# A change to a kernel

A Trainium2 kernel in raw Bass. Each change is traced through the code before it is run; then its result is given, and at the end why.

## The inputs

From the reference program:

~~~python
D_MODEL = 1024
BATCH = 1
SEQ = 512
DEPTH = 1
N_META = 16
BLOCK = 128
META_PAD = BLOCK - N_META
RET_HEADS = 4
RET_DK = D_MODEL // 8
RET_DV = D_MODEL // 4
DIFF_HEADS = 8
DIFF_HD = D_MODEL // 16
DIFF_VD = 2 * DIFF_HD
CONV_WIDTH = D_MODEL
CONV_K = 3
N_BRANCH = 3
BRANCH_W = D_MODEL
D_FF = 4 * D_MODEL
EPS = 1e-6
NEG_INF = -1e30
IN_WIDTHS = (RET_HEADS * RET_DK, RET_HEADS * RET_DK, RET_HEADS * RET_DV, RET_HEADS * RET_DV,
             2 * DIFF_HEADS * DIFF_HD, 2 * DIFF_HEADS * DIFF_HD, DIFF_HEADS * DIFF_VD,
             CONV_WIDTH, CONV_WIDTH, CONV_WIDTH, N_BRANCH * D_MODEL)
D_IN = sum(IN_WIDTHS)
CHUNK = 64
Q_BLOCK = 128
SB_HEADS = 8
SB_HEAD_DIM = 64
GLA_HEADS = 4
GLA_HEAD_DK = 128
GLA_HEAD_DV = 256
GATE_RANK = 16
GATE_TAU = 16.0
D_FF_2 = 2816
CONV_W = 3
N_BRANCHES = 2
SB_WIDTH = SB_HEADS * SB_HEAD_DIM
GLA_K_WIDTH = GLA_HEADS * GLA_HEAD_DK
GLA_V_WIDTH = GLA_HEADS * GLA_HEAD_DV
_drawn_inputs = setup_inputs
def setup_inputs(seed=0):
    out = dict(first_inputs(seed))
    for name, value in second_inputs(seed + 1).items():
        if name != "x":
            out[name + "_2"] = value
    return out
def setup_inputs(seed=0):
    import zlib
    import numpy as np
    out = dict(_drawn_inputs(seed))
    spreads = {}
    factors = {'diff_subln_w': 4.377,
     'gla_head_norm_2': 5.211,
     'norm_mix_post_2': 3.504,
     'norm_ffn_pre_2': 3.202,
     'conv_b_2': 5.115,
     'norm_ffn_post_2': 4.911}
    for name, (base, spread) in spreads.items():
        noise = np.random.default_rng([zlib.crc32(name.encode()), seed]).standard_normal(out[name].shape)
        drawn = base * np.exp(spread * noise) if base else spread * noise
        out[name] = __import__('jax').numpy.asarray(drawn.astype(out[name].dtype))
    for name, factor in factors.items():
        out[name] = (out[name] * factor).astype(out[name].dtype)
    return out
~~~

## The kernel

This version passes the check below. Parts that the changes do not touch are left out, as marked.

~~~python
from contextlib import ExitStack, contextmanager
from functools import partial
import numpy as np
import concourse.bass as bass
from concourse import mybir
F32 = mybir.dt.float32
F32R = mybir.dt.float32r
BF16 = mybir.dt.bfloat16
ALU = mybir.AluOpType
ACT = mybir.ActivationFunctionType
AX = mybir.AxisListType.X
P = 128
D = 1024
KC = D // P
NM = 16
SEQ = 512
T = NM + SEQ
HALF = T // 2
# ... lines 19 to 29 left out
COLS = {}
for _name, _n in (("norm1_w", 8), ("norm2_w", 8), ("final_norm_w", 8), ("diff_subln_w", 1), ("conv_w", 24),
                  ("norm_mix_pre_2", 8), ("gla_head_norm_2", 2), ("norm_mix_post_2", 8), ("norm_ffn_pre_2", 8),
                  ("norm_ffn_post_2", 8), ("conv_w_2", 3 * FT2), ("conv_b_2", FT2), ("b_gk_2", 4)):
# ... lines 34 to 39 stand in the diff
PHASES += [("sb_main", 20), ("sb_proj", 4), ("gla_lr", 1), ("gla_main", 24), ("gla_gates", 8),
           ("gla_proj", 8), ("w_o", 8)]
for _g, _n in enumerate(FFN2_GROUPS):
    PHASES += [(f"glu{_g}up", 2 * _n), (f"glu{_g}down", _n)]
START = {}
for _name, _n in PHASES:
    START[_name] = sum(p[1] for p in PHASES[:len(START)])
NSTRIP = sum(p[1] for p in PHASES)
def pos(base, k=0, i=0, step=2):
    return base + k + step * i, (base + k) // 2 + (step // 2) * i, (base + k) % 2
def flat(ap):
    return ap.rearrange("p a t -> p (a t)")
class Link:
    def __init__(self, eng, sem):
        self.eng, self.sem, self.base, self.n = eng, sem, 0, 0
# ... lines 55 to 60 left out
        before = self.base + self.n
# ... lines 62 to 66 left out
def first_then_loop(eng, count, body):
    body(0)
    with eng.Fori(1, count) as i:
        body(i)
def two(ap):
    return ap.rearrange("p (h t) -> p h t", h=2)
def build(nc, weights, cols, tables, consts, lam_rows, post_rows, x_t, meta2_t, wgk, gla_masks, res_dram,
          mrg_dram, out):
    ctx = ExitStack()
    with ctx:
        def sb(name, shape, dt=F32):
            return ctx.enter_context(nc.sbuf_tensor(name, shape, dt))
        def sem(name):
            return ctx.enter_context(nc.semaphore(name))
        def shared(name, shape):
            with nc.sbuf_tensor(name, shape, F32) as plain:
                pass
            return plain, sb(name + "_r", shape, F32R)
        xh, xl = sb("xh", [P, KC, T], F32R), sb("xl", [P, KC, T], F32R)
        bh, bl = sb("bh", [P, KC, T], F32R), sb("bl", [P, KC, T], F32R)
        wraw = sb("wraw", [P, 2, KC, P])
# ... lines 88 to 95 stand in the diff
        gate, gater = shared("gate", [P, T])
        rsq = sb("rsq", [P, T])
        wfw = sb("wfw", [P, KC])
        cst = sb("cst", [P, 4, P])
        ident, ones, ntri, nones = (cst[:, i, :] for i in range(4))
        col = sb("col", [P, NCOL])
        small = sb("small", [P, 8])
        stat = sb("stat", [P, 32])
        xrows, xrowsr = shared("xrows", [P, 5, T])
        glm = sb("glm", [P, 7, P // 2])
        sbmask = sb("sbmask", [P, 4 * P - 64], BF16)
        identb = sb("identb", [P, P], BF16)
# ... lines 108 to 113 stand in the diff
        SBW = SBA + SBB + SBC
        kkf = flat(kk)
        sbt = [kkf[:, SBW * e:SBW * e + SBW] for e in range(2)]
        sbr = [flat(kkr)[:, SBW * e:SBW * e + SBW] for e in range(2)]
        SBZ = 272 + 400 + 400
        sums = [[flat(r)[:, SBZ * e:SBZ * e + SBZ] for e in range(2)] for r in (xrows, xrowsr)]
# ... lines 120 to 153 left out
        w_loaded = [sem("w_loaded0"), sem("w_loaded1")]
        hi_done, lo_done = sem("hi_done"), sem("lo_done")
        mm_done = sem("mm_done")
        evicted = [sem("evicted0"), sem("evicted1")]
        in_ready, op_ready = sem("in_ready"), sem("op_ready")
# ... lines 159 to 166 left out
        sig_done, rsilu_done, u_scaled = sem("sig_done"), sem("rsilu_done"), sem("u_scaled")
        meta_scaled, meta_hi = sem("meta_scaled"), sem("meta_hi")
        r1_ready, s2_ready, r2_ready = sem("r1_ready"), sem("s2_ready"), sem("r2_ready")
# ... lines 170 to 175 stand in the diff
        centred, rsq_added, rsum_done, r_scaled = (sem(n) for n in ("centred", "rsq_added", "rsum_done", "r_scaled"))
        (dz_ready, ds_ready, dmax_ready, dp_ready, da_ready, dt_ready, dt_copied, do_ready, do_squared, do_summed,
         do_scaled) = (
# ... lines 179 to 186 left out
        const2_in, masks_made, pool_self = sem("const2_in"), sem("masks_made"), sem("pool_self")
# ... lines 188 to 208 left out
        def slot_ap(slot, n):
            return ps[:, 2 * slot, :] if n == SEQ else ps[:, 2 * slot:2 * slot + 2, 0:HALF]
# ... lines 211 to 234 left out
        def last_rows(b):
            return at[0:NM, b + 1, P * (b + 1) - NM:P * (b + 1)] if b < 3 else atm[0:NM, 0:NM]
        def query_blocks(s):
# ... lines 238 to 244 stand in the diff
        DSTRIP = START["diff_qkv"]
        def otile(h, v):
            return (4 + 2 * h + v) % 8
        def levels():
            return [(k, L, 0 if L <= NM // 2 else NM) for k, L in enumerate((64, 32, 16, 8, 4, 2, 1))]
# ... lines 250 to 254 left out
        def chunk(c):
            return (slice(0, NM), NM) if c == 0 else (slice(NM + P * (c - 1), NM + P * c), P)
        def by_token(r, t):
            return flat(r)[:, D * t:D * t + D]
        def by_bank(r, t, h):
            return flat(r)[:, D * t + SEQ * h:D * t + SEQ * h + SEQ]
        post_row, scr_rows = vt[:, 4, :], flat(res)
# ... lines 262 to 267 stand in the diff
        @block.sync
        def _(sp):
            def load(n, slot):
                sp.dma_start(wraw[:, slot], weights[bass.ds(n, 1)].rearrange("a p k n -> p (a k) n"))\
                    .then_inc(w_loaded[slot], 16)
            for q in range(4):
                sp.dma_start(res[:, 2 * q:2 * q + 2], x_t[:, 2 * q:2 * q + 2]).then_inc(x_in[q], 16)
# ... lines 275 to 281 stand in the diff
            if n_strips % 2:
                sp.wait_ge(lo_done, n_strips - 2)
                load(n_strips - 1, 0)
            for t in range(4):
                for h in range(2):
                    if t == 3 and h == 1:
                        continue
                    sp.wait_ge(out_ready[h], t + 1)
                    sp.dma_start(out[:, t, SEQ * h:SEQ * h + SEQ], by_bank(qq, t, h)).then_inc(stored, 16)
            sp.wait_ge(stored, 128)
        @block.scalar
        def _(act):
            link = Link(act, act_self)
            n_hi = n_sq = n_root = n_added = 0
            def table_set(number):
                act.add_instruction(mybir.InstLoadActFuncSet(name=nc.get_next_instruction_name(),
                                                             engine=mybir.EngineType.Activation,
                                                             act_func_set_id=number))
            def split_hi(n, half, slot):
                act.wait_ge(w_loaded[slot], 16 * half + 16)
                if not (isinstance(n, int) and n < 2):
                    act.wait_ge(mm_done, n - 1)
                nc.scalar.activation(wh[:, slot], wraw[:, slot], ACT.Copy).then_inc(hi_done, 1)
            def begin(n_half_slot, next_one):
                split_hi(*next_one)
                act.wait_ge(mm_done, n_half_slot[0] + 1)
            def hi_of(dst, src, scale=1.0):
                nc.scalar.activation(dst, src, ACT.Copy, scale=scale).then_inc(hf_hi, 1)
            def root(dst, src, scale, power=-0.5):
                nonlocal n_root
                n_root += 1
                nc.scalar.activation(dst, src, ACT.Ln, bias=small[:, 0:1], scale=scale).then_inc(ln_done, 1)
                act.wait_ge(ln_done, n_root)
                nc.scalar.activation(dst, dst, ACT.Exp, scale=power).then_inc(root_ready, 1)
# ... lines 316 to 321 left out
            for c in range(KC):
                act.wait_ge(x_in[c // 2], 16)
                hi_of(xh[:, c, :], res[:, c, :], wcol("norm1_w", c))
                if c == 0:
                    act.wait_ge(w_loaded[0], 16)
                    nc.scalar.activation(wh[:, 0, 0:2], wraw[:, 0, 0:2], ACT.Copy).then_inc(first_hi, 1)
                if c == 1:
                    nc.scalar.activation(wh[:, 0, 2:KC], wraw[:, 0, 2:KC], ACT.Copy).then_inc(hi_done, 1)
            n_hi += KC
            split_hi(1, 0, 1)
            for c in range(KC):
                nc.scalar.activation(qq[:, c, :], res[:, c, :], ACT.Square).then_inc(row_squared, 1)
# ... lines 334 to 351 left out
            def gates_out(B, n, ahead=False):
                nonlocal n_sig
                table_set(SIGMOID)
                def gate_and_branch(i):
                    p0, p1, p2 = pos(B, 0, i), pos(B, 1, i), pos(B, 2, i)
# ... lines 357 to 359 left out
                    act.wait_ge(evicted[p0[2]], p0[1] + 1)
# ... lines 361 to 363 left out
            def splits(B, count):
                with act.Fori(0, count // 2) as i:
                    for j in range(2):
                        split_hi(*pos(B, j + 1, i))
            def splits_and_root(B, src, n, dst, early=False):
                nonlocal n_sq, n_added
                tok = slice(T - n, T)
                split_hi(*pos(B, 1))
                split_hi(*pos(B, 2))
                for c in range(KC):
                    number, half, slot = pos(B, c)
# ... lines 375 to 391 left out
            def parts_of_rows(B, parts):
                split_hi(*pos(B, 1))
                split_hi(*pos(B, 2))
                for c in range(KC):
                    _, half, slot = pos(B, c)
# ... lines 397 to 441 left out
            for i in range(-3, N_DIFF + 6):
# ... lines 443 to 445 left out
                if 2 <= i < N_DIFF + 2:
# ... lines 447 to 457 left out
                    else:
# ... lines 459 to 461 left out
                        nc.scalar.activation(last_rows(b), ps[0:NM, 5, P - NM:P], ACT.Copy).then_inc(dt_copied, 1)
                if 0 <= i < N_DIFF:
# ... lines 464 to 468 left out
                    for e, (b, off) in enumerate(query_blocks(s)):
                        for m in range(2):
                            k = 2 * e + m
                            p = prob[i % 2][m][:, off:off + NM + P * (b + 1)]
                            last = nc.scalar.activation(p, p, ACT.Exp, bias=stat[:, c + 4 + k:c + 5 + k],
                                                        scale=DHD ** -0.5, accum_out=stat[:, c + 8 + k:c + 9 + k])
                    last.then_inc(dp_ready, 1)
                h, step = divmod(i, 3)
                if step == 1 and 0 <= h < DH:
# ... lines 478 to 480 left out
                    nc.scalar.activation(vt[0:NM, 4, P * h:P * h + P], ps[0:NM, 5, 2 * P:3 * P], ACT.Copy).then_inc(vt_done, 1)
                h, step = divmod(i - 5, 3)
                if step == 0 and 0 <= h < DH:
                    act.wait_ge(do_ready, h + 1)
                    if h >= 2:
                        act.wait_ge(op_ready, 2 * KC + h - 1)
                    nc.scalar.activation(dout[h % 2], ps[:, 6, :], ACT.Copy)
                    nc.scalar.activation(dsq[h % 2], ps[:, 6, :], ACT.Square).then_inc(do_squared, 1)
                    if h == DH - 1:
                        act.dma_start(res[:], x_t).then_inc(res_in, 16)
# ... lines 491 to 502 left out
            for c in range(KC + 1):
                if c < KC:
                    nc.scalar.activation(kk[:, c, NM:T], kk[:, c, NM:T], ACT.Sigmoid).then_inc(dg_ready, 1)
# ... lines 506 to 512 left out
            def ffn_input(c):
                hi_of(bh[:, c, NM:T], res[:, c, NM:T], wcol("norm2_w", c))
                nc.scalar.activation(qq[:, c, NM:T], res[:, c, NM:T], ACT.Square).then_inc(row_squared, 1)
            parts_of_rows(START["w_out"], ffn_input)
            n_hi += KC
# ... lines 518 to 540 stand in the diff
                    act.wait_ge(meta_scaled, 1)
                    nc.scalar.activation(bh[:, :, 0:NM], mscaled.rearrange("p (c t) -> p c t", c=KC), ACT.Copy)\
                        .then_inc(meta_hi, 1)
            def mix_input(c):
                hi_of(bh[:, c, NM:T], res[:, c, NM:T], wfw[:, c:c + 1])
# ... lines 546 to 568 left out
            def stick_hi(p, e):
# ... lines 570 to 572 left out
                nc.scalar.activation(sum2_hi[e], sums[0][e][:, P:272], ACT.Copy).then_inc(shi_done, 1)
# ... lines 574 to 578 left out
            for i in range(-3, 18):
# ... lines 580 to 585 left out
                if s == 0 and 0 <= p < SBP:
# ... lines 587 to 589 left out
                    nc.scalar.activation(vt[:, 4, P * p:P * p + P], ps[:, 6, 0:P], ACT.Copy).then_inc(vt_done, 1)
                if s == 0 and 1 <= p <= SBP:
                    act.wait_ge(so_ready, p)
                    nc.scalar.activation(xh[:, p - 1, NM:T], ps[:, 2, :], ACT.Copy)
                    nc.scalar.activation(xh[:, p - 1, 0:NM], ps[:, 5, 0:NM], ACT.Copy).then_inc(so_hi, 1)
# ... lines 595 to 644 left out
            for i in range(-6, 27):
# ... lines 646 to 652 left out
                if -1 <= i < 15:
                    C = chunk((i + 1) % 4)[1]
# ... lines 655 to 807 left out
        def _(dve):
# ... lines 809 to 811 left out
            def split_lo(n, half, slot):
                dve.wait_ge(hi_done, n + 1)
                nc.vector.tensor_tensor(wl[:, slot], wraw[:, slot], wh[:, slot].bitcast(F32), ALU.subtract)\
                    .then_inc(lo_done, 1)
            def begin(this, next_one):
                split_lo(*next_one)
                dve.wait_ge(mm_done, this[0] + 1)
# ... lines 819 to 1116 left out
            def gated_sum(B, gates, done, n, dst):
                tok = slice(T - n, T)
                for c in range(KC + 1):
                    if c < KC:
                        p0 = pos(B, c)
                        begin(p0, pos(B, c + 1))
                        dve.wait_ge(dg_ready, done + c + 1)
                        nc.vector.tensor_tensor(row(tmp[:, c % 2], n), slot_ap(p0[2], n), row(gates[c], n), ALU.mult)\
                            .then_inc(evicted[p0[2]], 1)
                        dve.wait_ge(evicted[p0[2]], p0[1] + 1)
                        m = mrg[:, c, tok]
                        nc.vector.tensor_tensor(m, m, tmp[:, c % 2, tok], ALU.add).then_inc(mrg_ready, 1)
                    if c:
                        lo_of(dst[1][:, c - 1, tok], mrg[:, c - 1, tok], dst[0][:, c - 1, tok], in_ready, n_hi + c)
# ... lines 1131 to 1171 stand in the diff
                    nc.vector.tensor_tensor(m3, res[:, :, 0:NM],
                                            wcols("norm_mix_pre_2").unsqueeze(2).to_broadcast([P, KC, NM]), ALU.mult)\
                        .then_inc(meta_scaled, 1)
                    dve.wait_ge(meta_hi, 1)
                    link(nc.vector.tensor_tensor(bl[:, :, 0:NM], m3, bh[:, :, 0:NM].bitcast(F32), ALU.subtract))
# ... lines 1177 to 1193 left out
            def sb_evict(j):
                n = SM + j
                dve.wait_ge(mm_done, n + 1)
                src = slot_ap(n % 2, T) if j < 3 else lone_ap(n, T) if j < 16 else wide_ap(n)
                dst = two(sb_target(j))
# ... lines 1199 to 1204 left out
            def sb_evict_half(j, k):
                n = SM + j
                tok = slice(HALF * k, HALF * k + HALF)
# ... lines 1208 to 1211 left out
                else:
                    dve.wait_ge(mm_done, n + 1)
# ... lines 1214 to 1436 left out
            for g, n_g in enumerate(FFN2_GROUPS):
# ... lines 1438 to 1486 left out
                for t in range(4):
                    if t < 3:
                        dve.wait_ge(tile_done, 3 * g + t + 1)
                    else:
                        dve.wait_ge(mm_done, B + n_g)
# ... lines 1492 to 1531 left out
        def _(pe):
            n_sq = n_added = 0
            def strip(p, src, n, chunks=range(KC), ready=None, alone=False, between={},
                      bank=None, free=False):
                number, half, slot = p
                hi, lo = (xh, xl) if src == "x" else (bh, bl)
                pe.wait_ge(lo_done if ready is not None else hi_done, number + 1)
                if not free and not (isinstance(half, int) and half == 0) and not (isinstance(number, int) and number == 2):
                    pe.wait_ge(evicted[slot], half)
                if bank is None:
                    bank = 2 * slot if not alone else number % 2 if n == SEQ else 0
                rows = [(slice(NM, T), ps[:, bank, :])] if n == SEQ else \
                    [(slice(HALF * k, HALF * k + HALF), ps[:, bank + k, 0:HALF]) for k in range(2)]
                passes = ((wh, hi), (wh, lo), (wl, hi))
                steps = [(c, *p) for c in chunks for p in passes] if ready is not None else \
                    [(c, *p) for p in passes for c in chunks]
                for k, (c, w, a) in enumerate(steps):
# ... lines 1549 to 1555 stand in the diff
                    if (k + 1) % 3 == 0 and k // 3 in between:
                        between[k // 3]()
                last.then_inc(mm_done, 1)
            def glu_sums():
                pe.wait_ge(sums_ready, 4)
                for q in range(2):
                    last = nc.tensor.matmul(ps[:, 4 + q, 0:HALF], ones, qq[:, 0, HALF * q:HALF * q + HALF], start=True,
                                            stop=True)
                last.then_inc(sums_done, 1)
            def two_strips(B, ready):
                up, gt = pos(B, 0), pos(B, 1)
                for number, half, slot in (up, gt):
                    pe.wait_ge(lo_done, number + 1)
                    pe.wait_ge(evicted[slot], half)
                def product(p, c, w, a):
                    for k in range(2 if p is up else 1):
                        o, tok = (ps[:, 2 * p[2] + k, 0:HALF], slice(HALF * k, HALF * k + HALF)) if p is up else \
# ... lines 1573 to 1582 left out
                for p in (up, gt):
                    for c in range(KC):
                        pe.wait_ge(in_ready, ready + c + 1)
                        ins = product(p, c, wh, xl)
                    ins.then_inc(mm_done, 1)
            def strips(B, count, src, n, ready=None, chunks=range(KC), between={}):
                lo = 0
                if ready is not None:
                    for j in range(2):
                        strip(pos(B, j), src, n, chunks=chunks, ready=ready if j == 0 else None,
                              between=between if j == 0 else {})
                    lo = 1
                with pe.Fori(lo, count // 2) as i:
                    for j in range(2):
                        strip(pos(B, j, i), src, n, chunks=chunks)
            def strips_and_sums(B, src, n, ready, chunks=range(KC)):
# ... lines 1599 to 1603 left out
                for k, squares in enumerate((hf[:, 0, :], tmp[:, 1, :])):
                    if k == 1:
                        pe.wait_ge(sq_ready, n_sq)
                    for tok, o in ([(slice(NM, T), ps[:, 4, :])] if n == SEQ else
                                   [(slice(HALF * q, HALF * q + HALF), ps[:, 4 + q, 0:HALF]) for q in range(2)]):
                        last = nc.tensor.matmul(o, ones, squares[:, tok], start=(k == 0), stop=(k == 1))
                last.then_inc(sq_used, KC)
            def first_strip():
                for c in range(KC):
                    if c == 0:
                        pe.wait_ge(first_lo, 1)
                    elif c == 2:
                        pe.wait_ge(lo_done, 1)
                    pe.wait_ge(in_ready, c + 1)
                    for w, a in ((wh, xh), (wh, xl), (wl, xh)):
                        for k in range(2):
                            last = nc.tensor.matmul(ps[:, k, 0:HALF], w[:, 0, c, :], a[:, c, HALF * k:HALF * k + HALF],
# ... lines 1621 to 1623 left out
            def first_sums():
                pe.wait_ge(const_in, 16)
                pe.wait_ge(sums_ready, 1)
                for q in range(2):
                    last = nc.tensor.matmul(ps[:, 4 + q, 0:HALF], ones, qq[:, 0, HALF * q:HALF * q + HALF], start=True,
                                            stop=True)
                last.then_inc(sums_done, 1)
            def ffn_sums():
                pe.wait_ge(sums_ready, 2)
                nc.tensor.matmul(ps[:, 4, :], ones, qq[:, 0, NM:T], start=True, stop=True).then_inc(sums_done, 1)
            def mix_sums():
# ... lines 1635 to 1638 left out
                for c in range(KC):
                    last = nc.tensor.matmul(ps[:, 6, 0:NM], ones, msq[:, NM * c:NM * c + NM], start=(c == 0),
# ... lines 1641 to 1763 left out
            for i in range(-3, N_DIFF + 5):
# ... lines 1765 to 1785 left out
                k = n - 2 if alone and i > N_DIFF - 3 else n - 1
                pe.wait_ge(evicted[k % 2], k // 2 + 1)
                strip((n, n // 2, n % 2), "x", SEQ if alone or s == 0 else T, alone=True)
# ... lines 1789 to 1798 stand in the diff
                if p:
                    pe.wait_ge(sw_done, 2 * p)
                else:
# ... lines 1802 to 1818 left out
            def logits(p):
# ... lines 1820 to 1822 left out
                for b, mask, tiles in groups:
                    if b == 1:
                        pe.wait_ge(vt_done, 16 + p + 1)
                    if b == 0 and p:
                        pe.wait_ge(op_ready, 7 * KC + p)
# ... lines 1828 to 1836 left out
            def subtract_sums(p, e, low):
# ... lines 1838 to 1855 left out
                last = add(a[:, 112:SEQ], nones_r, s0)
                if low:
                    last.then_inc(scum_done, 1)
            def strip_by_halves(n, waits, half_sem):
                slot = n % 2
                pe.wait_ge(hi_done, n + 1)
                for k in range(2):
                    pe.wait_ge(*waits[k])
                    for w, a in ((wh, bh), (wh, bl), (wl, bh)):
                        if w is wl and k == 0:
                            pe.wait_ge(lo_done, n + 1)
                        for c in range(KC):
                            last = nc.tensor.matmul(ps[:, k, 0:HALF], w[:, slot, c, :],
# ... lines 1869 to 2045 left out
            def token_major_product(g, n_g, done):
                B = START[f"glu{g}down"]
                passes = ((wh, bh), (wh, bl), (wl, bh))
                if g == 2:
                    _, half, slot = pos(B, 0)
                    pe.wait_ge(evicted[slot], half)
                    for h in range(2):
                        last = nc.tensor.matmul(ps[:, 2 * slot + h, :], xh[:, 0, 0:P], xh[:, 0, NM:T], start=True, stop=True)
                    last.then_inc(banks_opened, 1)
                n_last = 2 if g == len(FFN2_GROUPS) - 1 else 1
                for c in range(n_g - n_last):
                    pe.wait_ge(hi_done, B + c + 1)
                    pe.wait_ge(op_ready, done + c + 1)
                    for pair in ((2, 3), (0, 1)):
# ... lines 2060 to 2068 left out
                        for w, a in passes:
                            if w is wl and pair == (2, 3):
                                pe.wait_ge(lo_done, B + c + 1)
                            last = chunk_products(g, c, n_g, pair, w, a)
                    last.then_inc(mm_done, 1)
                c = n_g - 1
                if n_last == 2:
                    pe.wait_ge(lo_done, B + c)
                    pe.wait_ge(op_ready, done + c)
# ... lines 2078 to 2080 left out
                pe.wait_ge(lo_done, B + n_g)
                pe.wait_ge(op_ready, done + n_g)
                for t in range(4):
                    if n_last == 2:
                        for h in range(2):
                            for k in (c - 1, c) if t > 1 else (c,):
                                for w, a in passes:
                                    last = chunk_products(g, k, n_g, (t,), w, a, (h,))
                            last.then_inc(bank_done, 1)
                    else:
                        for w, a in passes:
                            last = chunk_products(g, c, n_g, (t,), w, a)
                        last.then_inc(tile_done if t < 3 else mm_done, 1)
            done = 8 * KC + SBP
# ... lines 2095 to 2115 left out
        def _(pool):
            for h in range(RH + DH):
                if h == 0:
                    pool.wait_ge(op_ready, KC)
                elif h == RH:
                    pool.wait_ge(op_ready, 2 * KC)
# ... lines 2122 to 2126 left out
            nc.gpsimd.memset(sbmask[:], 0.0).then_inc(pool_self, 1)
            def masked_where(lo, hi, base, step, per_partition, op):
                masked_where.n += 1
                pool.wait_ge(pool_self, masked_where.n)
                m = sbmask[:, lo:hi]
                nc.gpsimd.affine_select(out=m, in_=m, compare_op=op, fill=-1e30, base=base, pattern=[[step, hi - lo]],
                                        channel_multiplier=per_partition).then_inc(pool_self, 1)
            masked_where.n = 0
            for lo, hi, base in ((0, P, 0), (272, 400, 0), (416, 432, 112), (432, 448, 0)):
                masked_where(lo, hi, base, 1, -1, ALU.is_gt)
            masked_where(416, 432, -111, 0, 1, ALU.is_gt)
# ... lines 2138 to 2143 stand in the diff
                    m = 7 * h + k
                    if m >= 2:
                        pool.wait_ge(gx_ready, m - 1)
                    d, s_ = halves(grow[m % 2], L, lo), halves(cums[h % 2], L, lo)
# ... lines 2148 to 2150 left out
                    nc.gpsimd.tensor_tensor(d[:, :, 1, :], s_[:, :, 1, :], mid, ALU.subtract).then_inc(gd_ready, 1)
            for t in range(3):
# ... lines 2153 to 2155 left out
                nc.gpsimd.tensor_tensor(q, q, by_bank(kk, t, 1), ALU.add).then_inc(out_ready[1], 1)
# ... lines 2157 to 2160 left out
def weight_strips(a):
# ... lines 2162 to 2164 left out
    def tiles(w, first, n):
        return strips_of(w, range(first, first + P * n, P))
    def woven(*lists):
# ... lines 2168 to 2170 left out
    for h in range(RH):
        s += tiles(w, rq + P * h, 1) + tiles(w, rk + P * h, 1) + tiles(w, rv + RDV * h, 2)
    s += tiles(w, rg, 8)
    s += woven(tiles(w, gates, 8), tiles(a["w_branch"][0, 0], 0, 8))
    s += woven(tiles(w, dq, 8), tiles(w, dk, 8), tiles(w, dv, 8))
# ... lines 2176 to 2182 stand in the diff
        out[i, :, :x.shape[1]] = x
        out[i, :, x.shape[1]:] = 0
    return out
def second_strips(a, tiles, woven):
# ... lines 2187 to 2198 left out
    first = 0
# ... lines 2200 to 2222 left out
    for name, (_, n) in COLS.items():
# ... lines 2224 to 2233 left out
        "weights": weight_strips(a),
# ... lines 2235 to 2257 left out
~~~

## The check

Each version is built for the chip and then run in the instruction-level simulator with its race detector on. The run must end, and the outputs must be finite and agree with the reference within bounds. A version can fail by a data race, a semaphore race, a deadlock, NaN or inf, wrong values, a read of memory that it has not written, or a refusal by the build. The simulator fills memory that was never written with NaN and refuses most reads of bytes that still belong to an earlier tile.

## Change 1, to the kernel above

~~~diff
--- before.py
+++ after.py
@@ -34,6 +34,8 @@
     COLS[_name] = (sum(n for _, n in COLS.values()), _n)
 NCOL = sum(n for _, n in COLS.values())
 FFN2_GROUPS = (8, 8, 6)
+HALVES_WOVEN, IN_ORDER = (0, 4, 1, 5, 2, 6, 3, 7), tuple(range(KC))
+FF1_ORDER = (HALVES_WOVEN,) * 3 + (IN_ORDER,)
 PHASES = [("conv_in", 24), ("conv_out", 16), ("ret_qkv", 16), ("ret_gate", 8), ("ret_out", 16), ("diff_qkv", 24),
           ("diff_out", 16), ("w_out", 8)]
 PHASES += [(f"ffn{g}{s}", 8) for g in range(4) for s in ("up", "down")]
@@ -88,8 +90,8 @@
         wh, wl = sb("wh", [P, 2, KC, P], F32R), sb("wl", [P, 2, KC, P], F32R)
         qq = sb("qq", [P, KC, T])
         kk, kkr = shared("kk", [P, KC, T])
-        vt = sb("vt", [P, 5, D])
-        mrg = sb("mrg", [P, KC, T])
+        vt, vtr = shared("vt", [P, 5, D])
+        mrg, mrgr = shared("mrg", [P, KC, T])
         res = sb("res", [P, KC, T])
         tmp = sb("tmp", [P, 2, T])
         hf, hfr = shared("hf", [P, 2, T])
@@ -108,6 +110,16 @@
         lrw = sb("lrw", [P, 4 * P])
         lamr = sb("lamr", [P, 4 * DHD])
         ps = ctx.enter_context(nc.psum_tensor("ps", [P, 8, 512], F32))
+        BW, TH = 4 * P, SEQ // 2
+        areas = [flat(r)[:, 0:7 * BW].rearrange("p (b n) -> p b n", b=7) for r in (qq, kk)]
+        A11, A12, A21, A22, S4, S1, S2 = range(7)
+        S3 = A21
+        st_w = ([wh[:, k].rearrange("p k n -> p (k n)") for k in range(2)] + [flat(vtr)[:, 4 * D:5 * D]],
+                [wl[:, k].rearrange("p k n -> p (k n)") for k in range(2)] + [flat(xrowsr)[:, 0:D]])
+        t_raw_row = flat(xrows)[:, D:2 * D]
+        t_parts = [flat(r)[:, 0:4 * D].rearrange("p (c n) -> p c n", c=4) for r in (mrgr, vtr)]
+        T1, T3, T2, T4 = range(4)
+        FIRST, SECOND = slice(NM, NM + TH), slice(NM + TH, T)
         scr = res[:, :, :].rearrange("p c t -> p (c t)")
         SBP = SH // 2
         SBA, SBB, SBC = SEQ, 400, 448
@@ -170,6 +182,9 @@
         ln_done, root_ready = sem("ln_done"), sem("root_ready")
         hf_ready, hf_hi = sem("hf_ready"), sem("hf_hi")
         relu_ready = sem("relu_ready")
+        st_sums, st_hi, st_lo, st_mm, st_copied = (sem(n) for n in ("st_sums", "st_hi", "st_lo", "st_mm", "st_copied"))
+        st_third, st_last, st_open = sem("st_third"), sem("st_last"), sem("st_open")
+        t_made, t_hi, t_lo = sem("t_made"), sem("t_hi"), sem("t_lo")
         vtr_done, vt_done = sem("vtr_done"), sem("vt_done")
         lam_sums, lam_exps, eps_set = sem("lam_sums"), sem("lam_exps"), sem("eps_set")
         rz_ready, rs_masked, ro_ready, ro_copied = (sem(n) for n in ("rz_ready", "rs_masked", "ro_ready", "ro_copied"))
@@ -238,7 +253,7 @@
             return [(0, 0), (1, NM + P)] if s == 0 else [(s + 1, 0)]
         def turned_tiles(s):
             return [(0, 0), (1, 0), (1, 1)] if s == 0 else [(s + 1, k) for k in range(s + 2)]
-        msq, mscaled = mrg[:, 0, 0:KC * NM], mrg[:, 1, 0:KC * NM]
+        msq, mscaled = (flat(xrows)[:, 2 * D + KC * NM * k:2 * D + KC * NM * (k + 1)] for k in range(2))
         def lone_ap(n, w):
             return ps[:, n % 2, :] if w == SEQ else ps[:, 0:2, 0:HALF]
         N_DIFF = 3 * DH
@@ -262,6 +277,17 @@
         def banks(t):
             return ps[:, 2 * t:2 * t + 2, :].rearrange("p b n -> p (b n)")
         n_strips = NSTRIP
+        ST_GROUPS, ST_PAIRS = 3, 3
+        def st_pairs(g):
+            return [(ST_PAIRS * g + m - 1, START[f"ffn{g}down"] + 2 * m, 2 * m) for m in range(1, 4)]
+        def st_slot(q, b):
+            return (4 * (q % ST_PAIRS) + b + 2) % 3
+        def st_blocks(q, b):
+            first, n = ((A11, 1), (S1, 2), (A12, 2), (A22, 2))[b]
+            return areas[q % 2][:, first:first + n, :].rearrange("p b n -> p (b n)")
+        def st_bank(q, which):
+            z, o = {"x": (4, 0), "e": (4, 1), "b": (5, 0), "a": (5, 1)}[which]
+            return ps[:, z + 2 * (q % 2), TH * o:TH * o + TH]
         N_ROOTS = 1 + RH + DH + 1
         HI_BEFORE_FFN2 = 12 * KC + DH
         block = ctx.enter_context(nc.Block())
@@ -275,7 +301,20 @@
                 if q == 0:
                     load(0, 0)
             load(1, 1)
-            with sp.Fori(1, n_strips // 2) as i:
+            done = 1
+            for g in range(ST_GROUPS):
+                for q, n0, _ in st_pairs(g):
+                    if done < n0 // 2:
+                        with sp.Fori(done, n0 // 2) as i:
+                            for k in range(2):
+                                sp.wait_ge(lo_done, 2 * i + k - 1)
+                                load(2 * i + k, k)
+                    sp.wait_ge(lo_done, n0 - 2)
+                    for k in range(2):
+                        sp.dma_start(areas[q % 2][:, 2 * k:2 * k + 2, :].rearrange("p b n -> p (b n)"),
+                                     weights[n0 + k].rearrange("p k n -> p (k n)")).then_inc(w_loaded[k], 16)
+                    done = n0 // 2 + 1
+            with sp.Fori(done, n_strips // 2) as i:
                 for k in range(2):
                     sp.wait_ge(lo_done, 2 * i + k - 1)
                     load(2 * i + k, k)
@@ -518,23 +557,68 @@
             act.dma_start(res[:, :, 0:NM], meta2_t).then_inc(meta_in, 16)
             act.dma_start(glm[:], gla_masks).then_inc(const2_in, 16)
             act.dma_start(lrw[0:NM, :], wgk).then_inc(const2_in, 16)
+            def st_split_hi(q, n0, b):
+                if b == 0:
+                    act.wait_ge(w_loaded[0], 16 * (n0 // 2) + 16)
+                elif b == 1:
+                    act.wait_ge(w_loaded[1], 16 * (n0 // 2) + 16)
+                if b:
+                    act.wait_ge(st_sums, 3 * q + b)
+                if b == 3:
+                    act.wait_ge(st_mm, 5 * q + 1)
+                elif q % ST_PAIRS:
+                    act.wait_ge(*((st_mm, 5 * q - 2), (st_mm, 5 * q), (mm_done, n0))[b])
+                elif b:
+                    act.wait_ge(mm_done, n0 - 2 + b)
+                src = st_blocks(q, b)
+                nc.scalar.activation(st_w[0][st_slot(q, b)][:, 0:src.shape[-1]], src, ACT.Copy)\
+                    .then_inc(hi_done if b % 2 else st_hi, 1)
+            def st_copy(q, src, dst, product, k):
+                act.wait_ge(st_mm, 5 * q + product)
+                if k == 0 and q >= 2:
+                    act.wait_ge(st_last, q - 1)
+                nc.scalar.activation(st_bank(q, dst), st_bank(q, src), ACT.Copy).then_inc(st_copied, 1)
+            def st_down(g):
+                pairs = st_pairs(g)
+                for b in range(3):
+                    st_split_hi(*pairs[0][:2], b)
+                for m, (q, n0, _) in enumerate(pairs):
+                    st_copy(q, "x", "a", 1, 0)
+                    st_split_hi(q, n0, 3)
+                    st_copy(q, "a", "b", 3, 1)
+                    if m + 1 < len(pairs):
+                        for b in range(3):
+                            st_split_hi(*pairs[m + 1][:2], b)
+            act.wait_ge(st_open, 1)
             for g in range(4):
                 B = START[f"ffn{g}up"]
+                woven = g < ST_GROUPS
                 def up_strips(i):
                     for j in range(2):
                         p0, p1 = pos(B, j, i), pos(B, j + 1, i)
                         split_hi(*p1)
-                        if g == 0 and isinstance(i, int) and j == 0:
+                        if g == 0 and i == 0 and j == 0:
                             act.wait_ge(sums_done, 2)
                             root(rsq[:, NM:T], ps[:, 4, :], 1.0 / D, -1.0)
                         act.wait_ge(mm_done, p0[0] + 1)
                         nc.scalar.activation(tmp[:, j, NM:T], slot_ap(p0[2], SEQ), ACT.Relu).then_inc(relu_ready, 1)
                         act.wait_ge(u_scaled, KC * g + 2 * i + j + 1)
-                        hi_of(flat(xh[:, bass.ds(2 * i + j, 1), NM:T]), hf[:, j, NM:T])
-                first_then_loop(act, KC // 2, up_strips)
+                        row_ = xh[:, i + 4 * j, NM:T] if woven else flat(xh[:, bass.ds(2 * i + j, 1), NM:T])
+                        hi_of(row_, hf[:, j, NM:T])
+                    if woven:
+                        if i == 3:
+                            split_hi(*pos(START[f"ffn{g}down"], 1))
+                        act.wait_ge(t_made, 4 * g + i + 1)
+                        nc.scalar.activation(t_parts[0][:, i, :], t_raw_row, ACT.Copy).then_inc(t_hi, 1)
+                if woven:
+                    for i in range(KC // 2):
+                        up_strips(i)
+                else:
+                    first_then_loop(act, KC // 2, up_strips)
                 n_hi += KC
-                if g < 3:
-                    splits(START[f"ffn{g}down"], KC)
+                if woven:
+                    st_down(g)
+                    split_hi(*pos(START[f"ffn{g}down"], KC))
                 if g == 2:
                     act.wait_ge(meta_in, 16)
                     nc.scalar.activation(msq.rearrange("p (c t) -> p c t", c=KC), res[:, :, 0:NM], ACT.Square)
@@ -1131,41 +1215,100 @@
             gated_sum(B, [kk[:, c, :] for c in range(KC)], 0, SEQ, (xh, xl))
             n_hi += KC
             n_x += KC
-            def accumulate(B, n=SEQ):
-                with dve.Fori(0, KC // 2) as i:
-                    for j in range(2):
-                        p0 = pos(B, j, i)
-                        begin(p0, pos(B, j + 1, i))
-                        r = flat(res[:, bass.ds(2 * i + j, 1), T - n:T])
-                        nc.vector.tensor_tensor(r, slot_ap(p0[2], n), r, ALU.add).then_inc(evicted[p0[2]], 1)
             dve.wait_ge(res_in, 16)
             finished_rows(START["w_out"], res, lambda d: wcol("norm2_w", d), (bh, bl), (qq,), KC)
             n_hi += KC
             n_x += KC
+            def t_sums(g, i):
+                t = t_raw_row.rearrange("p (s n) -> p s n", s=4)
+                link(nc.vector.tensor_tensor(t[:, 0:2, :], hf[:, :, SECOND], two(hf[:, 0, NM:T]), ALU.subtract))
+                link(nc.vector.tensor_tensor(t[:, T2, :], hf[:, 1, SECOND], t[:, T1, :], ALU.subtract))
+                nc.vector.tensor_tensor(t[:, T4, :], hf[:, 1, FIRST], t[:, T2, :], ALU.subtract).then_inc(t_made, 1)
+            def t_low(g, i):
+                dve.wait_ge(t_hi, 4 * g + i + 1)
+                nc.vector.tensor_tensor(t_parts[1][:, i, :], t_raw_row, t_parts[0][:, i, :].bitcast(F32), ALU.subtract)\
+                    .then_inc(t_lo, 1)
+            def st_split_lo(q, n0, b):
+                dve.wait_ge(*((st_hi, 2 * q + 1), (hi_done, n0 + 1), (st_hi, 2 * q + 2), (hi_done, n0 + 2))[b])
+                src, slot = st_blocks(q, b), st_slot(q, b)
+                n = src.shape[-1]
+                nc.vector.tensor_tensor(st_w[1][slot][:, 0:n], src, st_w[0][slot][:, 0:n].bitcast(F32), ALU.subtract)\
+                    .then_inc(lo_done if b % 2 else st_lo, 1)
+            def st_down(g):
+                B, pairs = START[f"ffn{g}down"], st_pairs(g)
+                for k in range(2):
+                    if k == 0:
+                        split_lo(*pos(B, 1))
+                        t_low(g, 3)
+                    st_split_lo(*pairs[0][:2], k)
+                    p = pos(B, k)
+                    dve.wait_ge(mm_done, p[0] + 1)
+                    nc.vector.tensor_tensor(res[:, k, NM:T], slot_ap(p[2], SEQ), res[:, k, NM:T], ALU.add)\
+                        .then_inc(evicted[p[2]], 1)
+                st_split_lo(*pairs[0][:2], 2)
+                for m, (q, n0, c) in enumerate(pairs):
+                    nxt = pairs[m + 1][:2] if m + 1 < len(pairs) else None
+                    dve.wait_ge(st_mm, 5 * q + 2)
+                    second = res[:, c:c + 2, SECOND]
+                    nc.vector.tensor_tensor(second, st_bank(q, "e").unsqueeze(1).to_broadcast([P, 2, TH]), second, ALU.add)\
+                        .then_inc(evicted[0], 1)
+                    st_split_lo(q, n0, 3)
+                    if nxt:
+                        st_split_lo(*nxt, 0)
+                    dve.wait_ge(st_mm, 5 * q + 4)
+                    nc.vector.tensor_tensor(res[:, c, FIRST], st_bank(q, "x"), res[:, c, FIRST], ALU.add)\
+                        .then_inc(evicted[1], 1)
+                    dve.wait_ge(st_mm, 5 * q + 5)
+                    dve.wait_ge(evicted[0], n0 // 2 + 1)
+                    nc.vector.tensor_tensor(res[:, c + 1, SECOND], st_bank(q, "a"), res[:, c + 1, SECOND], ALU.add)\
+                        .then_inc(st_third, 1)
+                    if nxt:
+                        st_split_lo(*nxt, 1)
+                    else:
+                        split_lo(*pos(B, KC))
+                    dve.wait_ge(mm_done, n0 + 2)
+                    span = NM + TH
+                    r = flat(res)[:, T * c + span:T * c + 3 * span].rearrange("p (h t) -> p h t", h=2)[:, :, 0:TH]
+                    nc.vector.tensor_tensor(r, ps[:, 5 + 2 * (q % 2), :].rearrange("p (h t) -> p h t", h=2), r, ALU.add)\
+                        .then_inc(st_last, 1)
+                    if nxt:
+                        st_split_lo(*nxt, 2)
             for g in range(4):
                 B = START[f"ffn{g}up"]
+                woven = g < ST_GROUPS
                 def up_strips(i):
                     for j in range(2):
                         p0 = pos(B, j, i)
-                        begin(p0, pos(B, j + 1, i))
+                        split_lo(*pos(B, j + 1, i))
+                        if woven and i and j == 0:
+                            t_low(g, i - 1)
+                        dve.wait_ge(mm_done, p0[0] + 1)
                         dve.wait_ge(relu_ready, KC * g + 2 * i + j + 1)
                         dve.wait_ge(op_ready, (3 + g) * KC + 2 * i + j - 1)
                         nc.vector.scalar_tensor_tensor(out=hf[:, j, NM:T], in0=slot_ap(p0[2], SEQ), scalar=0.0,
                                                        in1=tmp[:, j, NM:T], op0=ALU.max, op1=ALU.mult)\
                             .then_inc(evicted[p0[2]], 1)
-                        if g == 0 and isinstance(i, int) and j == 0:
+                        if g == 0 and i == 0 and j == 0:
                             root_made()
                         dve.wait_ge(evicted[p0[2]], p0[1] + 1)
                         nc.vector.tensor_tensor(hf[:, j, NM:T], hf[:, j, NM:T], rsq[:, NM:T], ALU.mult)\
                             .then_inc(u_scaled, 1)
                         dve.wait_ge(u_scaled, KC * g + 2 * i + j + 1)
-                        c = bass.ds(2 * i + j, 1)
+                        if woven and j and i < 3:
+                            t_sums(g, i)
+                        c = bass.ds(i + 4 * j if woven else 2 * i + j, 1)
                         lo_of(flat(xl[:, c, NM:T]), hf[:, j, NM:T], flat(xh[:, c, NM:T]), op_ready,
                               n_hi + 2 * i + j + 1)
-                first_then_loop(dve, KC // 2, up_strips)
+                    if woven and i == 3:
+                        t_sums(g, i)
+                if woven:
+                    for i in range(KC // 2):
+                        up_strips(i)
+                else:
+                    first_then_loop(dve, KC // 2, up_strips)
                 n_hi += KC
-                if g < 3:
-                    accumulate(START[f"ffn{g}down"])
+                if woven:
+                    st_down(g)
                 if g == 2:
                     dve.wait_ge(meta_in, 16)
                     m3 = mscaled.rearrange("p (c t) -> p c t", c=KC)
@@ -1549,7 +1692,7 @@
                     if ready is None and w is wl and c == chunks[0]:
                         pe.wait_ge(lo_done, number + 1)
                     elif ready is not None and w is wh and a is hi:
-                        pe.wait_ge(ready[0], ready[1] + c + 1)
+                        pe.wait_ge(ready[0], ready[1] + chunks.index(c) + 1)
                     for tok, o in rows:
                         last = nc.tensor.matmul(o, w[:, slot, c, :], a[:, c, tok], start=(k == 0),
                                                 stop=(k == len(steps) - 1))
@@ -1789,10 +1932,59 @@
             B = START["diff_out"] + KC
             strips(B, KC, "b", SEQ, ready=(op_ready, 2 * KC))
             strips(START["w_out"], KC, "x", SEQ, ready=(in_ready, KC))
+            def st_product(q, bank, b, block, acts, first=False):
+                k = st_slot(q, b)
+                w_hi, w_lo = (st_w[p][k][:, BW * block:BW * block + BW].rearrange("p (c n) -> p c n", c=4) for p in range(2))
+                for w, a in ((w_hi, acts[0]), (w_hi, acts[1]), (w_lo, acts[0])):
+                    if w is w_lo and block == 0:
+                        n0 = START[f"ffn{q // ST_PAIRS}down"] + 2 * (q % ST_PAIRS) + 2
+                        pe.wait_ge(*((st_lo, 2 * q + 1), (lo_done, n0 + 1), (st_lo, 2 * q + 2), (lo_done, n0 + 2))[b])
+                    for c in range(4):
+                        last = nc.tensor.matmul(st_bank(q, bank), w[:, c, :], a(c), start=(first and c == 0 and w is w_hi
+                                                                                          and a is acts[0]),
+                                                stop=(c == 3 and w is w_lo), skip_group_check=True)
+                return last
+            def quarter(first_chunk, tok):
+                return tuple((lambda c, r=r: r[:, first_chunk + c, tok]) for r in (xh, xl))
+            def t_sum(t):
+                return tuple((lambda c, r=r: r[:, c, TH * t:TH * t + TH]) for r in t_parts)
+            def st_pair(g, q, n0):
+                pe.wait_ge(st_hi, 2 * q + 1)
+                if q >= 2:
+                    pe.wait_ge(evicted[1], (n0 - 4 if q % ST_PAIRS >= 2 else st_pairs(g - 1)[q % ST_PAIRS + 1][1]) // 2 + 1)
+                st_product(q, "x", 0, 0, quarter(0, FIRST), first=True).then_inc(st_mm, 1)
+                pe.wait_ge(hi_done, n0 + 1)
+                pe.wait_ge(t_lo, 4 * g + 4)
+                st_product(q, "e", 1, 0, t_sum(T1)).then_inc(st_mm, 1)
+                pe.wait_ge(st_copied, 2 * q + 1)
+                st_product(q, "a", 1, 1, t_sum(T2)).then_inc(st_mm, 1)
+                pe.wait_ge(st_hi, 2 * q + 2)
+                st_product(q, "x", 2, 0, quarter(4, FIRST)).then_inc(st_mm, 1)
+                pe.wait_ge(st_copied, 2 * q + 2)
+                st_product(q, "a", 2, 1, t_sum(T3)).then_inc(st_mm, 1)
+                pe.wait_ge(hi_done, n0 + 2)
+                st_s4 = st_product_s4(q, n0)
+                st_s4.then_inc(mm_done, 1)
+                pe.wait_ge(st_third, q + 1)
+                st_product(q, "a", 3, 0, t_sum(T4)).then_inc(mm_done, 1)
+            def st_product_s4(q, n0):
+                pe.wait_ge(lo_done, n0 + 2)
+                return st_product(q, "b", 3, 1, quarter(4, SECOND))
+            def open_banks():
+                for z in (5, 7):
+                    last = nc.tensor.matmul(ps[:, z, :], bh[:, 0, NM:NM + P], bh[:, 0, NM:T], start=True, stop=True)
+                last.then_inc(st_open, 1)
             for g in range(4):
                 strips(START[f"ffn{g}up"], KC, "b", SEQ, ready=(in_ready, 2 * KC) if g == 0 else None,
-                       between={5: ffn_sums} if g == 0 else {})
-                strips(START[f"ffn{g}down"], KC, "x", SEQ, ready=(op_ready, (3 + g) * KC))
+                       between={5: ffn_sums, 6: open_banks} if g == 0 else {})
+                B = START[f"ffn{g}down"]
+                if g < ST_GROUPS:
+                    strip(pos(B, 0), "x", SEQ, chunks=HALVES_WOVEN, ready=(op_ready, (3 + g) * KC))
+                    strip(pos(B, 1), "x", SEQ)
+                    for q, n0, _ in st_pairs(g):
+                        st_pair(g, q, n0)
+                else:
+                    strips(B, KC, "x", SEQ, ready=(op_ready, (3 + g) * KC))
             def turn_values_sb(p):
                 n = SM + 3 * p
                 pe.wait_ge(evicted[n % 2], n // 2 + 1)
@@ -2138,6 +2330,19 @@
             pool.wait_ge(const_in, 16)
             pool.wait_ge(pool_self, 6)
             nc.gpsimd.tensor_copy(identb[:], ident).then_inc(masks_made, 1)
+            n_self = 6
+            for g in range(ST_GROUPS):
+                for q, n0, _ in st_pairs(g):
+                    r = areas[q % 2]
+                    for k in range(2):
+                        pool.wait_ge(w_loaded[k], 16 * (n0 // 2) + 16)
+                    nc.gpsimd.tensor_tensor(r[:, S1, :], r[:, A21, :], r[:, A22, :], ALU.add).then_inc(pool_self, 1)
+                    n_self += 1
+                    pool.wait_ge(pool_self, n_self)
+                    nc.gpsimd.tensor_tensor(r[:, S2, :], r[:, S1, :], r[:, A11, :], ALU.subtract).then_inc(st_sums, 1)
+                    nc.gpsimd.tensor_tensor(r[:, S3, :], r[:, A11, :], r[:, A21, :], ALU.subtract).then_inc(st_sums, 1)
+                    pool.wait_ge(st_sums, 3 * q + 1)
+                    nc.gpsimd.tensor_tensor(r[:, S4, :], r[:, A12, :], r[:, S2, :], ALU.subtract).then_inc(st_sums, 1)
             for h in range(GH):
                 pool.wait_ge(gcum_done, 2 * h + 1)
                 for k, L, lo in levels():
@@ -2176,7 +2381,8 @@
     s += tiles(w, gates + D, 8) + tiles(a["w_branch"][0, 1], 0, 8)
     s += tiles(a["w_out"][0], 0, 8)
     for g in range(4):
-        s += tiles(a["w_up"][0], g * D, 8) + tiles(a["w_down"][0][g * D:g * D + D], 0, 8)
+        up = tiles(a["w_up"][0], g * D, 8)
+        s += [up[c] for c in FF1_ORDER[g]] + tiles(a["w_down"][0][g * D:g * D + D], 0, 8)
     s += second_strips(a, tiles, woven)
     out = np.empty((len(s), P, KC, P), np.float32)
     for i, x in enumerate(s):
~~~

### Trace

1. The hunks in order:
- Constants: HALVES_WOVEN and FF1_ORDER, the order of the ffn up strips.
- Buffers: vt and mrg get F32R twins at the same size. areas (7 blocks of 512 columns) lie over qq and kk, st_w over wh, wl, vtr row 4 and xrowsr 0:1024. t_raw_row is xrows 1024:2048, and t_parts are 4096 columns of mrgr and of vtr.
- Semaphores: st_sums, st_hi, st_lo, st_mm, st_copied, st_third, st_last, st_open, t_made, t_hi, t_lo.
- msq and mscaled move to xrows 2048:2304.
- Helpers: st_pairs, st_slot, st_blocks, st_bank (banks 4 to 7 in halves).
- SP: the load loop is cut around nine strip pairs, which still increment w_loaded.
- ACT, DVE, PE, Pool: Winograd products for down strips 2 to 7 of groups 0 to 2.
- The `ready` wait uses chunks.index(c). The host reorders the up strips.

2. Numbers. The phases before ffn0up sum to 24+16+16+8+16+24+16+8 = 128. So ffn0up starts at 128, ffn0down at 136, ffn1down at 152 and ffn2down at 168. Pairs have n0 = 138, 140, 142, 154, 156, 158, 170, 172, 174 for q = 0 to 8.

3. Algebra. Strip n0 fills A11 and A12, and strip n0+1 fills A21 and A22, each 2*512 = 1024 columns. Pool makes S1 = A21+A22, S2 = S1-A11, S3 = A11-A21 over A21, and S4 = A12-S2. S3 overwrites A21 after S1 read it, and `pool.wait_ge(pool_self, n_self)` orders that. t_sums, with hf[0] = chunk i and hf[1] = chunk i+4, gives T1 = B12-B11, T3 = B22-B12, T2 = B22-T1, T4 = B21-T2. Bank x ends as A11·B11 + A12·B21. Bank a becomes P1+S2T2, then +S3T3, then +A22T4. Bank b is U2+S4B22, and e is S1T1, added to both SECOND rows. The last view starts at 528c+272 and steps 272: row c SECOND, then row c+1 FIRST. All four outputs are right.

4. Are the written-bits right? x opens bank 4 or 6 with start, which clears the bank's bits, so e, without start, overwrites. Banks 5 and 7 get all 512 columns set by open_banks, and nothing printed clears them between pairs. The Trainium skill on PSUM says ACT writes leave bits alone and a matmul without the first flag adds where the bit is set. ACT waits `st_open` first, so the copied seed is accumulated upon. Closed.

5. Weight slots. (4r+b+2)%3 gives 2,0,1,2 / 0,1,2,0 / 1,2,0,1. For q=0, b1 overwrites wh slot 0 after mm_done 137, b2 slot 1 after mm_done 138, and b3 slot 2 after st_mm 1. For q=1 the waits are st_mm 3, st_mm 5 and mm_done 140, each the last reader of the slot. The closing split_hi of strip 144 needs slot 0, last read by q=2's b2; it waits mm_done 143, the S4 product behind those readers. Closed.

6. PSUM byte reuse. For q=2, x waits evicted[1] at (142-4)//2+1 = 70, q=0's x read. For q=3 it waits 140//2+1 = 71, q=1's. The copy to a waits st_last q-1, which covers q-2. Bytes are ordered.

7. PSUM banks rather than bytes. After st_mm 5q+1, ACT runs `st_copy(q, "x", "a", 1, 0)`, reading bank 4 columns 0:256. PE meanwhile waits only hi_done and t_lo and issues e into bank 4 columns 256:512; its st_copied wait comes after e. Likewise DVE reads e after st_mm 5q+2, with no order against product 4 into x, and reads a with no order against S4 into b in the same bank. The Trainium skill on PSUM says two engines in one bank and quadrant collide even on disjoint columns. This is a real hazard; whether this check reports disjoint columns is not settled by the printed lines.

8. Area reuse. q=2's load into qq waits lo_done 140, which is q=0's b3 split, the last read of that area. q=0's load waits lo_done 136; strip 135's split needs mm_done 134, after ffn_sums read qq. Data bytes are ordered.

9. Is w_loaded still held to one load in flight? Before, load(n) waited lo_done n-1, meaning strip n-2 of that slot was split and its DMA had landed. Now `with sp.Fori(done, n0 // 2)` with 1 to 69 ends at i = 68: load(136,0) after lo_done 135, load(137,1) after lo_done 136. Next comes `sp.wait_ge(lo_done, n0 - 2)`, which is 136 and already met. The two area DMAs follow at once with `.then_inc(w_loaded[k], 16)`.

10. On w_loaded[1], strip 137's DMA and strip 139's DMA are thus issued with no landing between them. ACT's split_hi(137) waits w_loaded[1] ≥ 16*68+16 = 1104, starting from 1088. Does anything keep the second DMA's increments out? lo_done 136 is strip 135's split and says nothing of 137. Eight increments from each DMA reach 1104 with strip 137 half landed. The Trainium skill's DMA page describes this: two DMAs in flight sharing one semaphore let the later one's engine completions fill the earlier count, and DMAs through one queue are not completion-ordered.

11. The same holds for w_loaded[0]: load 136 is released at lo_done 135, and strip 138's DMA at 136. It repeats at q=1, where n0=140 waits lo_done 138, which needs strips 136 and 137 only, not q=0's loads. Area waits at 1120 can then be met by a mix. All three groups repeat it.

12. Other places. Evicted counts stay one per strip slot: e gives evicted[0], x gives evicted[1]. t_parts need 4096 columns; mrgr has 4224 and vtr 5120. msq ends at 2304 of xrows' 2640. chunks.index(c) maps 0,4,1,5 to arrivals 1 to 4, matching the woven op order. ACT's st_open wait precedes its split of strip 129, while PE opens the banks inside strip 128, so there is no cycle.

13. Weighing. Arithmetic, slots and written-bits hold. The first fault met is the wait on w_loaded[1] for strip 137, which two DMAs' increments can meet; it precedes the bank-sharing products of pair 0. It is structural, though a detector that takes one queue's DMAs as ordered could let it by. The bank overlap ranks second. The forecast is a semaphore race.

Verdict before the run: it fails with a semaphore race (chance of passing: 36 in 100).

### Result

The version failed with a semaphore race.

~~~text
SemaphoreRace: Activation (I-1184) waits for semaphore $100 w_loaded0 >= 1104, which can be met by SP (I-72) (incremented it to 1104) and also by SP (I-84) (incremented it to 1120): on hardware the wait may pass after either.
~~~

## Trying a fix

Step 11 of the trace found this fault. Activation's wait for 1104 on w_loaded0 is strip 136's; SP I-72 is its load, and I-84, incrementing to 1120, is strip 138's. Step 10 has the slip on w_loaded[1]. Each area DMA needs its slot's preceding strip split first.

~~~diff
--- before.py
+++ after.py
@@ -310,6 +310,6 @@
                                 sp.wait_ge(lo_done, 2 * i + k - 1)
                                 load(2 * i + k, k)
-                    sp.wait_ge(lo_done, n0 - 2)
                     for k in range(2):
+                        sp.wait_ge(lo_done, n0 + k - 1)
                         sp.dma_start(areas[q % 2][:, 2 * k:2 * k + 2, :].rearrange("p b n -> p (b n)"),
                                      weights[n0 + k].rearrange("p k n -> p (k n)")).then_inc(w_loaded[k], 16)
~~~

Waits at 137 and 138, then 139 and 140, order each area DMA after the split counted on `lo_done` for the slot's preceding strip, hence after its landing; Pool's waits precede that split through st_sums. No awaited split needs the DMA it releases, so no cycle arises, and area reuse is held more tightly. All nine pairs are covered. The main remaining risk is a hidden fault, above all the shared PSUM banks of step 7. Chance of passing: 62 in 100.

The patched version failed with a data race.

~~~text
PsumBankConflict: PSUM bank conflict (core 0): Activation READ(ps) and the earlier PE WRITE(ps) both use PSUM bank 4, partitions 0-31, and nothing orders them: the earlier instruction is PE instruction #4780 and engine Activation is only synchronized with PE instructions through #4772. Two engines may not access one 2048-byte PSUM bank within the same 32-partition quadrant at the same time, reads included and whether or not their bytes overlap (here partitions 0-127 on PE and 0-127 on Activation): the bank is one single-ported RAM per partition and the hardware does not arbitrate. On trn2 the NEFF runs to completion and NRT reports TRAINIUM_NC_ERROR_TYPE_PSUM_COLLISION (NRT_EXEC_COMPLETED_WITH_ERR, code 1004), a colliding read can return corrupted data and a colliding Activation or DVE write is mostly dropped; measured for every pairing of a PE write, an Activation read or write and a DVE read or write in one block, clean across quadrants and across banks. Order the two with a semaphore wait, or put them on different banks. (neuron-cc's scheduler fences such pairs, in a pass concours
~~~

### A second try, on top of the first

No SemaphoreRace is left on w_loaded0: the first fault is gone and one it hid shows, which step 7 found. Activation's READ of PSUM bank 4 is likely q=0's `st_copy(q, "x", "a", 1, 0)`, ordered by st_mm through PE #4772, while #4780 is then a matmul of product e. `st_bank` puts x and e in one bank. DVE's e read against product 4 into x is the same slip, as is DVE's third read, of a, against `st_product_s4` writing b beside it. e needs a bank apart: the SEQ strips use banks 0 and 2, so 1 and 3 serve. There x's start no longer clears e's bits, so e needs its own. The a and b halves share one final read, so S4 is better placed behind st_third.

~~~diff
--- before.py
+++ after.py
@@ -287,5 +287,5 @@
             return areas[q % 2][:, first:first + n, :].rearrange("p b n -> p (b n)")
         def st_bank(q, which):
-            z, o = {"x": (4, 0), "e": (4, 1), "b": (5, 0), "a": (5, 1)}[which]
+            z, o = {"x": (4, 0), "e": (1, 0), "b": (5, 0), "a": (5, 1)}[which]
             return ps[:, z + 2 * (q % 2), TH * o:TH * o + TH]
         N_ROOTS = 1 + RH + DH + 1
@@ -1956,5 +1956,5 @@
                 pe.wait_ge(hi_done, n0 + 1)
                 pe.wait_ge(t_lo, 4 * g + 4)
-                st_product(q, "e", 1, 0, t_sum(T1)).then_inc(st_mm, 1)
+                st_product(q, "e", 1, 0, t_sum(T1), first=True).then_inc(st_mm, 1)
                 pe.wait_ge(st_copied, 2 * q + 1)
                 st_product(q, "a", 1, 1, t_sum(T2)).then_inc(st_mm, 1)
@@ -1964,7 +1964,7 @@
                 st_product(q, "a", 2, 1, t_sum(T3)).then_inc(st_mm, 1)
                 pe.wait_ge(hi_done, n0 + 2)
+                pe.wait_ge(st_third, q + 1)
                 st_s4 = st_product_s4(q, n0)
                 st_s4.then_inc(mm_done, 1)
-                pe.wait_ge(st_third, q + 1)
                 st_product(q, "a", 3, 0, t_sum(T4)).then_inc(mm_done, 1)
             def st_product_s4(q, n0):
~~~

x and e no longer share a bank, and S4 starts after DVE's third read. That read needs st_mm 5q+5 and the b3 split, neither of which needs S4, so no cycle arises. Banks 1 and 3 are free of SEQ strips; st_third orders e's read before the next e. Open risks are readers of those banks in left-out lines and a further fault behind this one. Chance of passing: 72 in 100.

The patched version passed the check.

The run confirms that separate banks for x and e, with S4 behind `st_third`, clear the conflict; the patched version was not run on a chip. The patch cures both faults. It gives up earlier area DMAs and S4 beside DVE's read of a. "Banks 1 and 3 are free of SEQ strips" is false: `alone` ones take `number % 2`, so bank 1 too, though not here. Free banks rest on left-out lines.

## Why change 1 failed

The rule of the first fault is in its message and in the Trainium skill's DMA page: two DMAs in flight on one semaphore can fill each other's count, so a chip could read a half-landed `wraw`. In the kernel before the change, `sp.wait_ge(lo_done, 2 * i + k - 1)` stood before each load of the loop. It showed that the slot's previous strip had landed and been split.

The second fault's rule is in its message and in the Trainium skill's PSUM page: two engines may not use one bank in one quadrant at the same time, reads included, even on disjoint columns. Before the change the strips of these phases took banks 0 and 2 in turn, and PE waited on `evicted[slot]` before it wrote a bank again. The running sums in halves of banks 4 to 7 came with the change. Order over the bytes of one half does not order the bank.

The trace in hindsight. Steps 9 to 11 decided the first fault and step 7 the second. Step 13 is false in "The first fault met is the wait on w_loaded[1] for strip 137": the message names `w_loaded0 >= 1104`, strip 136's wait, which ACT meets earlier. Step 11 had that pair, but step 13 passed it over. Step 12 is loose in "msq ends at 2304": `msq` ends at 2176 and `mscaled` at 2304, which still fits in 2640.

Step 7 left open whether the check reports disjoint columns. The run after the first try settles it: the check refuses them whether or not the bytes overlap. In the patched version x and e have a bank each, while a and b still share one and S4 is ordered behind DVE's read of a. The pass supports the arithmetic of step 3 and the slots of step 5, which the patches leave alone. Of step 4's account, e now opens its own bank instead of relying on x's start.

To carry over. When a change diverts some DMAs of a counted stream to new buffers, check that each still waits until the previous DMAs on that semaphore have landed, wherever a wait counts those DMAs alone. A wait for a count that the preceding load already waited for adds no order. When running sums are packed into halves of PSUM banks, check the order of the engines by bank and quadrant, and not by bytes alone.
